# Two-layer trunk: recurrent mixing, top-k attention and gated feed-forward blocks

A Trainium2 kernel in Tile, and a series of changes to it. Each change is traced through the code, then its result is given.

The kernel keeps the activations `h` in SBUF and runs the stages of `STAGES` over the token ranges `A` and `B`. `Weights` streams the weight units from `wall` in the order of `plan`, rounds each to a high part in `whi` and forms the low part in `wlo` or loads it back from DRAM, and `mm3` accumulates three products in a PSUM bank. `Norm` sums squares per token, reduces them with matmuls against `ones`, takes the inverse root with `newton` and broadcasts it through PSUM. Generators stand for the main stage and the side chains; `run` and `early` interleave them by the modelled times of `Clock`, under `tc.manual_schedule()`. Tile supplies the semaphores and gives slots by tag, and `Pairs` hands out fourteen shared operand tiles by hand.

## The inputs

The reference program's inputs, by name, type and shape:

~~~text
x: float32 [1, 512, 1024]
meta: float32 [16, 1024]
norm_g: float32 [2, 3, 1024]
ffn_w_in: float32 [2, 2, 1024, 5632]
ffn_w_out: float32 [2, 2, 2816, 1024]
rk_mix: float32 [1, 6, 1024]
rk_w_r: float32 [1, 1024, 1024]
rk_w_k: float32 [1, 1024, 1024]
rk_w_v: float32 [1, 1024, 1024]
rk_w_o: float32 [1, 1024, 1024]
rk_w0: float32 [1, 1024]
rk_w1: float32 [1, 1024, 64]
rk_w2: float32 [1, 64, 1024]
rk_a0: float32 [1, 1024]
rk_a1: float32 [1, 1024, 64]
rk_a2: float32 [1, 64, 1024]
rk_g1: float32 [1, 1024, 160]
rk_g2: float32 [1, 160, 1024]
rk_k_k: float32 [1, 1024]
rk_k_a: float32 [1, 1024]
rk_r_k: float32 [1, 16, 64]
rk_lnx_g: float32 [1, 1024]
rk_lnx_b: float32 [1, 1024]
at_w_in: float32 [1, 1024, 2120]
at_q_g: float32 [1, 64]
at_k_g: float32 [1, 64]
at_w_o: float32 [1, 1024, 1024]
~~~

## The kernel

This version passes the check below. Parts that the changes do not touch are left out, as marked.

~~~python
import math
from contextlib import ExitStack, contextmanager
import numpy as np
import concourse.bass as bass
import concourse.tile as tile
from concourse import mybir
from concourse._compat import with_exitstack
F32 = mybir.dt.float32
F32R = mybir.dt.float32r
I32 = mybir.dt.int32
AF = mybir.ActivationFunctionType
OP = mybir.AluOpType
AX = mybir.AxisListType
D = 1024
DT = 8
T = 528
NMETA = 16
FF = 2816
FT = 22
NTOK = 512
A = (0, 272)
B = (272, 528)
QA = (16, 272)
QB = (272, 528)
EPS = 1e-6
BIG = 1e30
TOPK = 128
CH = 32
GROUPS = ((0, 6), (6, 12), (12, 18), (18, 22))
IDX_W = 584
KVQ_W = 512
NG, MIX, W0, A0, KK, KA, RK, LNG, LNB = 0, 48, 96, 104, 112, 120, 128, 136, 144
QG, OKA = 152, 154
NVEC = 162
EHALF = math.exp(-0.5)
UP = 17.0
FULL = {"pA": 2000.0, "pB": 1500.0, "f01a": 1500.0, "kvqA": 1500.0, "f10b": 1500.0, "f11a": 3000.0}
EVENTS_FIRST, EVENTS_EVERY = 17, 8
def blk(key, k, m):
    return (key, k, m * 128, (m + 1) * 128)
def first_tiles(f0, f1):
    return [(f, m) for f in range(f0, f0 + 3) for m in range(2)] + [(f, 2) for f in range(f0, f0 + 3)] + \
        [(f, m) for f in range(f0 + 3, f1) for m in range(3)]
# ... lines 44 to 58 left out
PHASE = [[[d] for d in range(6)] + [[6, 7]], [[0, 1]] + [[d] for d in range(2, 6)] + [[6, 7]]]
# ... lines 60 to 95 left out
def idx_blocks():
    return [("idx", d, g * 292, (g + 1) * 292) for g in range(2) for d in range(DT)]
def kvq_blocks():
    return [("kvq", d, g * KVQ_W, (g + 1) * KVQ_W) for g in range(3) for d in range(DT)]
def ao_blocks():
    return [blk("ao", d, m) for m in range(DT) for d in range(DT)]
SAVED, SAVE_FROM, SAVE_EVERY = 14, 25, 3
KEPT = range(4, 10)
AGAIN = range(2, 25, 2)
STAGES = (("ffn", 0, 0), ("proj",), ("ffn", 0, 0), ("out",), ("proj",), ("ffn", 0, 1), ("out",), ("ffn", 1, 0),
          ("ffn", 0, 1, (0, 2)), ("idx",), ("ffn", 0, 1, (2, 4)), ("kvq",), ("ffn", 1, 0), ("ao",), ("idx",), ("kvq",),
          ("ffn", 1, 1), ("ao",), ("ffn", 1, 1))
def plan(stages=STAGES):
    f = {"ffn": ffn_blocks, "proj": proj_blocks, "out": out_blocks, "idx": idx_blocks, "kvq": kvq_blocks,
         "ao": ao_blocks}
    units, width, projs, outs, ffns = [], 1024, [], [], []
    for name, *args in stages:
        if name in ("proj", "out"):
            (projs if name == "proj" else outs).append(len(units))
            width = 1024
        else:
            ffns.append(len(units))
        for piece in f[name](*args):
            w = piece[3] - piece[2]
            if not units or width + w > (512 if len(units) < 3 else 1024):
                units.append([])
                width = 0
            units[-1].append((piece, width))
            width += w
        if name in ("proj", "out"):
            width = 1024
    kind = {p + i: ("again", i) for p in projs for i in range(SAVED)}
    for p, k in zip(outs, ("keep", "again")):
        kind.update((p + i, (k, SAVED + i)) for i in KEPT)
    for p, k in ((1, "keep"), (ffns[1], "again")):
        kind.update((p + i, (k, 100 + i)) for i in AGAIN)
    assert all(units[1 + i] == units[ffns[1] + i] for i in AGAIN)
    order, early = [], 0
    for u, unit in enumerate(units):
        order.append((u, *kind.get(u, ("use", None))))
        if early < SAVED and u >= SAVE_FROM and (u - SAVE_FROM) % SAVE_EVERY == 0:
            order.append((projs[0] + early, "save", early))
            early += 1
    assert early == SAVED and order[-1][0] == len(units) - 1
    return units, order
def unit_width(u):
    (_, _, c0, c1), at = u[-1]
    return at + c1 - c0
def pack(units, mats):
    wall, c = np.empty(128 * sum(unit_width(u) for u in units), np.float32), 0
    for u in units:
# ... lines 147 to 152 left out
class Weights:
    def __init__(self, nc, pool, dram, wall, plan, raw_bufs, bufs, ahead):
        units, order = plan
        self.nc, self.pool, self.dram, self.wall = nc, pool, dram, wall
        self.units, self.kind, self.key = [units[u] for u, _, _ in order], [o[1] for o in order], [o[2] for o in order]
        self.raw_bufs, self.bufs, self.ahead = raw_bufs, bufs, ahead
        self.flat = [(i, p) for i, unit in enumerate(self.units) if self.kind[i] != "save" for p in unit]
        start = 128 * np.concatenate([[0], np.cumsum([unit_width(u) for u in units])])
        self.start = [start[u] for u, _, _ in order]
        self.pos = self.nraw = self.nhi = self.nlo = self.nback = 0
        self.raw, self.hi, self.lo, self.saved = {}, {}, {}, {}
    def load(self):
# ... lines 165 to 167 left out
        r = self.pool.tile([128, 1024], F32, name="wraw", bufs=self.raw_bufs)
# ... lines 169 to 171 left out
    def round(self, last):
        n = len(self.units)
        while self.nhi <= min(last, n - 1):
# ... lines 175 to 177 left out
            hi = self.pool.tile([128, 1024], F32R, name="whi", bufs=self.bufs)
# ... lines 179 to 181 left out
    def split(self, last):
        while self.nlo <= min(last, len(self.units) - 1):
            u = self.nlo
            self.round(u)
            self.back(u)
            r = self.raw.pop(u)
            w = r.shape[1]
            if self.kind[u] != "again":
                lo = self.pool.tile([128, 1024], F32R, name="wlo", bufs=self.bufs)
                self.nc.vector.tensor_sub(lo[:, :w], r, self.hi[u][:, :w].bitcast(F32))
                self.lo[u] = lo
            if self.kind[u] in ("save", "keep"):
                d = self.saved[self.key[u]] = self.dram.tile([128, 1024], F32, name=f"lo{self.key[u]}")
                self.nc.sync.dma_start(d, lo.bitcast(F32))
            self.nlo += 1
    def back(self, last):
        for u in range(self.nback, min(last + 1, len(self.units))):
            if self.kind[u] == "again":
                self.lo[u] = self.pool.tile([128, 1024], F32R, name="wlo", bufs=self.bufs)
                self.nc.sync.dma_start(self.lo[u].bitcast(F32), self.saved[self.key[u]])
            elif u > self.nlo:
                return
            self.nback = u + 1
    def prefetch(self, n):
        if self.pos < len(self.flat):
            self.split(self.flat[self.pos][0] + n)
    def take(self, piece):
        u, (p, at) = self.flat[self.pos]
        assert p == piece, (self.pos, p, piece)
        n = self.ahead + ("save" in self.kind[u + 1:u + 4])
        self.split(u + n)
        self.back(u + 3)
        if at >= 512:
            self.round(u + n + 1)
        self.pos += 1
        s = slice(at, at + piece[3] - piece[2])
        return self.hi[u][:, s], self.lo[u][:, s]
class Clock:
    PRICE = {"tensor": (2, 0.417), "vector": (75, 1.042), "scalar": (90, 0.834), "gpsimd": (90, 2.3)}
    SIGNAL, OWN = 250.0, 130.0
    DMA, DMA_ISSUE, DMA_BYTE = 2000.0, 60.0, 0.0031
    def __init__(self):
        self.t = dict.fromkeys((*self.PRICE, "sync", "dma"), 0.0)
        self.chain = self.table = None
        self.slot, self.seen, self.free, self.count, self.bufs = {}, {}, {}, {}, {}
    def tile(self, ap, bufs):
        x = ap.tensor
        k = self.count[x.tag] = self.count.get(x.tag, -1) + 1
        self.slot[x.name] = (x.tag, k % bufs)
        self.bufs[x.tag] = bufs
# ... lines 232 to 236 left out
    def when(self, engine, ap, write):
# ... lines 238 to 253 left out
        return t, list_, (write, p0, p1, c0, c1, engine)
    def late(self, out, *ins):
        if isinstance(out, str):
            tag, bufs = out, self.bufs.get(out, 1)
# ... lines 258 to 262 left out
    def add(self, engine, key, args, kw):
        aps = [a for a in (*args, *kw.values()) if hasattr(a, "tensor")]
        outs = [a for k, a in kw.items() if k in ("out", "accum_out")]
        outs += [] if "out" in kw else aps[:1]
        at = [self.when(engine, a, any(a is o for o in outs)) for a in aps]
        t = self.t
        start = max([t[engine]] + [x[0] for x in at])
        sizes = [int(np.prod(a.shape[1:])) for a in aps]
        if key == "dma_start":
            t[engine] = start + self.DMA_ISSUE
            t["dma"] = max(t["dma"], start) + 4 * sizes[0] * aps[0].shape[0] * self.DMA_BYTE
            end = max(t["dma"], start) + self.DMA
            at = [(x, l, (*p[:5], "dma")) for x, l, p in at]
        else:
            fixed, each = self.PRICE[engine]
            n = max(sizes)
            if engine == "tensor":
                n = max(sizes[0], aps[1].shape[-1])
                if aps[1].dtype == F32:
                    quarter = key == "matmul" and aps[1].shape[0] <= 64 and aps[1].shape[-1] <= 64
                    n *= 3 if quarter else 4 if key == "matmul" else 2
            table = next((a for a in args if a in (AF.Silu, AF.Exp, AF.Sigmoid)), None) if engine == "scalar" else None
            if table and table != self.table:
                self.table = table
                start += 1300
            end = t[engine] = start + fixed + n * each
            end += self.SIGNAL
            if self.chain and engine != "tensor":
                self.chain.ready = max(self.chain.ready, end)
        for _, list_, place in at:
            list_.append((end, *place))
            if len(list_) > 60:
                del list_[:30]
class Timed:
    def __init__(self, engine, name, clock):
        self.engine, self.name, self.clock = engine, name, clock
    def __getattr__(self, key):
# ... lines 300 to 305 left out
class Core:
    def __init__(self, nc, clock):
        for k in (*Clock.PRICE, "sync"):
            setattr(self, k, Timed(getattr(nc, k), k, clock))
class Pool:
    def __init__(self, pool, bufs, clock):
        self.pool, self.bufs, self.clock = pool, bufs, clock
    def tile(self, *args, **kw):
        t = self.pool.tile(*args, **kw)
        self.clock.tile(t, kw.get("bufs", self.bufs))
        return t
class Chain:
    def __init__(self, gen):
        self.gen, self.ready = gen, 0.0
class Lag:
    def __init__(self):
        self.queue = []
    def later(self, ticks, f):
        self.queue.append([ticks, f])
    def tick(self):
# ... lines 326 to 335 left out
class Split:
    def __init__(self, pool, n, r, name, bufs=1):
        self.t0 = r[0]
        self.hi = pool.tile([128, n, r[1] - r[0]], F32R, name=name + "_hi", bufs=bufs)
        self.lo = pool.tile([128, n, r[1] - r[0]], F32R, name=name + "_lo", bufs=bufs)
# ... lines 341 to 343 left out
class Pairs:
    def __init__(self, pool, n):
        self.pool, self.free = pool, list(range(n))
    def take(self):
        k = self.free.pop(0)
        return k, self.pool.tile([128, 2, 272], F32R, name=f"p{k}")
    def give(self, t):
        self.free.append(t[0])
class Rows:
    def __init__(self, pairs, r):
        self.pairs, self.t0, self.tiles = pairs, r[0], {}
    def at(self, k, r):
        if k not in self.tiles:
            self.tiles[k] = self.pairs.take()
        t = self.tiles[k][1]
        s = slice(r[0] - self.t0, r[1] - self.t0)
        return t[:, 0, s], t[:, 1, s]
    def give(self):
        for k in sorted(self.tiles):
            self.pairs.give(self.tiles.pop(k))
CST = (("ident", 128), ("bd", 128), ("mask", 64), ("reset", 297), ("hsel", 2), ("causal", 128), ("cos", 80),
       ("sin", 80))
def constants():
    c = {"ident": np.eye(128), "bd": np.kron(np.eye(2), np.ones((64, 64)))}
    s, t = np.arange(CH)[:, None], np.arange(CH)[None, :]
    c["mask"] = np.tile(np.concatenate([s < t, s <= t], 1), (4, 1))
    c["reset"] = np.tile((np.arange(297) % 33 != 0)[None, :], (128, 1))
    c["hsel"] = np.kron(np.eye(2), np.ones((64, 1)))
    c["causal"] = np.triu(np.full((128, 128), -BIG), 1)
    inv = np.float32(500000.0) ** (-np.arange(0, 16, 2, dtype=np.float32) / np.float32(16))
    pos = np.arange(128)[:, None] + np.array([0, 16, 144, 272, 400])[None, :]
    ang = np.tile(pos[:, :, None].astype(np.float32) * inv.astype(np.float32), 2)
    c["cos"] = np.cos(ang).reshape(128, 80)
    c["sin"] = np.sin(ang).reshape(128, 80)
    return np.concatenate([np.asarray(c[k], np.float32) for k, _ in CST], 1)
@with_exitstack
def trunk(ctx, tc, wall, plan, h0, vec, cstd, gqk, out, stop=None, gap=0.0, share=400.0, slack=200.0, fulls={}):
# ... lines 381 to 383 left out
    def tile_pool(name, bufs=1, **kw):
        with tc.tile_pool(name=name, bufs=bufs, **(kw if "space" in kw else dict(reuse_waits="tile", **kw))) as pool:
            yield Pool(pool, bufs, clock)
    consts = ctx.enter_context(tile_pool("consts"))
    wpool = ctx.enter_context(tile_pool("wpool"))
    work = ctx.enter_context(tile_pool("work", 2))
    psum = ctx.enter_context(tile_pool("psum", space=bass.MemoryType.PSUM))
    dram = ctx.enter_context(tile_pool("dram", space=bass.MemoryType.DRAM))
    ctx.enter_context(tc.manual_schedule())
    W = Weights(nc, wpool, dram, wall, plan, raw_bufs=4, bufs=4, ahead=2)
    h = consts.tile([128, DT, T], F32, name="h")
    def load_h(r, d0, d1):
        nc.sync.dma_start(h[:, d0:d1, r[0]:r[1]], h0[:, d0:d1, r[0]:r[1]])
# ... lines 397 to 403 left out
    vecs = consts.tile([128, NVEC], F32, name="vecs")
    nc.gpsimd.dma_start(vecs[:, :154], vec)
    cst = {}
    def load_constants(pool, *keys):
        c0 = 0
        for k, w in CST:
            if k in keys:
                cst[k] = pool.tile([128, w], F32, name=k)
# ... lines 412 to 417 left out
    ones = consts.tile([128, 128], F32, name="ones")
    nc.vector.memset(ones, 1.0 / D)
    small = consts.tile([128, 4], F32, name="small")
# ... lines 421 to 423 left out
    def col(c):
        return vecs[:, c:c + 1]
    def bank():
        return psum.tile([128, 512], F32, name="acc", bufs=4)
    def bbank(tag="bg"):
        return psum.tile([128, 512], F32, name=tag, bufs={"bg": 3, "ry": 1}[tag])
    def mm3(p, w, x, first, last):
        nc.tensor.matmul(p, w[0], x[0], start=first, stop=False)
        nc.tensor.matmul(p, w[0], x[1], start=False, stop=False)
        nc.tensor.matmul(p, w[1], x[0], start=False, stop=last)
    def split(hi, lo, src):
        nc.scalar.activation(hi, src, AF.Copy)
        nc.vector.tensor_sub(lo, src, hi.bitcast(F32))
    def newton(y, x, it, a):
        nc.vector.tensor_scalar(it, x.bitcast(I32), 1, None, op0=OP.logical_shift_right)
        nc.vector.tensor_scalar(y.bitcast(I32), it, -1.0, 1597463007.0, op0=OP.mult, op1=OP.add)
        for _ in range(3):
            nc.vector.tensor_mul(a, x, y)
            nc.vector.scalar_tensor_tensor(a, a, -0.5, y, op0=OP.mult, op1=OP.mult)
            nc.vector.scalar_tensor_tensor(y, a, 1.5, y, op0=OP.add, op1=OP.mult)
    class Norm:
        def __init__(self, i):
            self.gcol = NG + 8 * i
            self.ss, self.last, self.rstd = {}, {}, {}
        def add(self, d, r, lag=None):
            n = r[1] - r[0]
            hs = h[:, d, r[0]:r[1]]
            def square():
                if d == 0 or d == DT - 1:
                    t = work.tile([128, 272], F32, name="last" if d else "ss", bufs=2)
                    (self.last if d else self.ss)[r] = t
                else:
                    t = work.tile([128, 272], F32, name="tb", bufs=4)
                nc.scalar.activation(t[:, :n], hs, AF.Square)
                if 0 < d < DT - 1:
                    add = lambda: nc.vector.tensor_add(self.ss[r][:, :n], self.ss[r][:, :n], t[:, :n])
                    lag.later(1, add) if lag else add()
            lag.later(1, square) if lag else square()
        def stat(self, r, keep=True):
            if r in self.rstd:
                return None
            n = r[1] - r[0]
            q = 68 if n == 272 else 128
            nq = n // q
            p = bbank()
            for i, src in enumerate((self.ss[r], self.last[r])):
                for j in range(nq):
                    nc.tensor.matmul(p[:q, j:j + 1], src[:, j * q:j * q + q], ones[:, 0:1],
                                     start=i == j == 0, stop=i == 1, skip_group_check=True)
            st = work.tile([128, 3, 4], F32, name="nst", bufs=1)
            it = work.tile([128, 4], I32, name="nsti", bufs=1)
            x, y, a = (st[:q, j, :nq] for j in range(3))
            nc.vector.tensor_scalar(x, p[:q, :nq], EPS, None, op0=OP.add)
            newton(y, x, it[:q, :nq], a)
            def spread():
                p = bbank()
                for j in range(nq):
                    nc.tensor.matmul(p[:, j * q:j * q + q], y[:, j:j + 1].to_broadcast([q, 128]), ident[:q, :q],
                                     start=True, stop=True)
                self.rstd[r] = p
                if keep:
                    self.rstd[r] = work.tile([128, 272], F32, name="rstd", bufs=2)
                    nc.scalar.activation(self.rstd[r][:, :n], p[:, :n], AF.Copy)
# ... lines 487 to 494 left out
        def steps(self, X, r):
            n = r[1] - r[0]
            ts = {}
            for d in range(DT + 1):
                if d < DT:
                    ts[d] = work.tile([128, 288], F32, name="tb", bufs=4)
                    self.apply(d, r, ts[d][:, :n])
                if d:
                    split(*X.at(d - 1, r), ts[d - 1][:, :n])
                if d in (2, 4):
                    W.prefetch(d // 2)
                yield
# ... lines 507 to 515 left out
    def residual(m, r, p, c):
        s = slice(*r)
        nc.vector.scalar_tensor_tensor(h[:, m, s], p, c, h[:, m, s], op0=OP.mult, op1=OP.add)
    def ffn(l, j, r, X, HID, nxt=None, done=None, groups=(0, 4), norm=None, xdone=None, tanh=False):
# ... lines 520 to 522 left out
        def gate_up(pg, pu, f):
            g = work.tile([128, 288], F32, name="ta")
            t = work.tile([128, 288], F32, name="tb", bufs=4)
# ... lines 526 to 532 left out
            elif tanh:
# ... lines 534 to 536 left out
                nc.scalar.activation(g[:, :n], pg[:, :n], AF.Tanh, scale=0.5)
                lag.later(1, double)
            else:
                nc.scalar.activation(g[:, :n], pg[:, :n], AF.Silu)
                lag.later(1, lambda: nc.vector.tensor_mul(t[:, :n], g[:, :n], pu[:, :n]))
            lag.later(2, lambda: nc.scalar.activation(hi, t[:, :n], AF.Copy))
            lag.later(3, lambda: nc.vector.tensor_sub(lo, t[:, :n], hi.bitcast(F32)))
        def finish(m, p, last):
            residual(m, r, p[:, :n], 0.25 if tanh else 0.5)
            if last and nxt:
                nxt.add(m, r, lag)
            if last and done:
                done(m, r)
        for g in range(*groups):
            f0, f1 = GROUPS[g]
# ... lines 552 to 618 left out
    def step(c):
# ... lines 620 to 628 left out
        return x is not None
    def run(main, name=""):
        full = fulls.get(name, FULL.get(name, 3000.0))
        for need in main:
            stuck = []
            while need:
                c = min((c for c in chains if c not in stuck), key=lambda c: c.ready, default=None)
                if c is None or max(c.ready, clock.t["tensor"]) + slack > clock.late(*need):
                    break
                if not step(c):
                    stuck.append(c)
            end = clock.t["tensor"] + share
            stuck = []
            while clock.t["tensor"] < end and max(clock.t["vector"], clock.t["scalar"]) < clock.t["tensor"] + full:
                c = next((c for c in chains if c not in stuck and c.ready + gap <= clock.t["tensor"]), None)
                if c is None:
                    break
                if not step(c):
                    stuck.append(c)
    def drain():
        stuck = []
        while chains:
            c = min((c for c in chains if c not in stuck), key=lambda c: c.ready)
            clock.t["tensor"] = max(clock.t["tensor"], c.ready)
            stuck = [] if step(c) else stuck + [c]
    def early(main, norm, r, at=12, X=None, start=0, every=4, apart=0):
        steps = spread = None
        due = 10 ** 6
        own = Chain(None)
        def mine(f, *a):
            clock.chain = own
            x = f(*a)
            clock.chain = None
            return x
        for i, c in enumerate(main):
            if i == at:
                spread = mine(norm.stat, r)
            elif i > at + apart and spread and own.ready + gap < clock.t["tensor"]:
                spread = mine(spread)
                due = i + 3
            if X and i >= start and i > at and not spread and (own.ready - 800 <= clock.t["tensor"] or i >= due):
                steps = steps or norm.steps(X(), r)
                mine(next, steps, None)
                due = i + every
            yield c
        if spread:
            spread()
        if X:
            steps = steps or norm.steps(X(), r)
            for _ in steps:
                pass
    class Range:
        def __init__(self, r):
            self.r = r
            self.pad = 16 if r == A else 0
            self.n = r[1] - r[0] + self.pad
            self.nch = self.n // CH
            self.have = set()
            self.parts = [(0, 8, 32), (8, 9, 16)] if self.pad else [(0, 8, 32)]
            self.L, self.T = {}, {}
        def spread(self, dst, p, f, **kw):
            nc.scalar.activation(dst[:, :8], chunks(p[:, :256]), f, **kw)
            if self.pad:
                nc.scalar.activation(dst[:, 8, :self.pad], p[:, 256:], f, **kw)
    hnlast = consts.tile([128, DT, 1], F32, name="hnlast")
    def chunks(ap):
        return ap.rearrange("p (c t) -> p c t", t=CH)
    def proj(R, norm, pairs, core, ahead):
        r, pad, nch = R.r, R.pad, R.nch
        n = R.n - pad
        hn2 = [core.tile([128, 4, 1 + 288], F32, name="ynat", bufs=2) for _ in range(2)]
# ... lines 700 to 707 left out
        xx = [core.tile([128, 4, 288], F32, name="bu", bufs=2) for _ in range(2)]
        xm, slot, late = {}, {}, []
        def mix(i, d):
            x = work.tile([128, 288], F32, name="tb", bufs=4)
            nc.vector.scalar_tensor_tensor(x[:, :n], xx[d // 4][:, d % 4, :n], col(MIX + 8 * i + d),
                                           hn[d][:, 1:1 + n], op0=OP.mult, op1=OP.add)
            slot[i, d] = pairs.take()
            hi, lo = (slot[i, d][1][:, j, :n] for j in range(2))
            def make():
                nc.scalar.activation(hi, x[:, :n], AF.Copy)
                nc.gpsimd.tensor_tensor(lo, x[:, :n], hi.bitcast(F32), op=OP.subtract)
                xm[i, d] = hi, lo
            if late:
                late.pop()()
            late.append(make)
            if not queue:
                late.pop()()
        queue = [(i, d) for i in (2, 1, 4, 3, 0, 5) for d in range(DT)]
        def done(i, *ds):
            for d in ds:
                pairs.give(slot.pop((i, d)))
        def mixes(k):
            while k and queue and pairs.free:
                i, d = queue.pop(0)
                if i == 2:
                    norm.apply(d, r, hn[d][:, 1:1 + n])
                    nc.vector.tensor_sub(xx[d // 4][:, d % 4, :n], hn[d][:, 0:n], hn[d][:, 1:1 + n])
                mix(i, d)
                if i == 2 and pad and d % 4 == 3:
                    nc.scalar.activation(hnlast[:, d - 3:d + 1], hn2[d // 4][:, :, n:n + 1], AF.Copy)
                k -= 1
        def need(i, d):
            while (i, d) not in xm:
                if pairs.free and queue:
                    mixes(1)
                else:
                    late.pop()()
            return xm[i, d]
        R.AR = core.tile([128, DT, 9, 2, CH], F32, name="AR")
        R.BKV = core.tile([128, DT, 9, 3, CH], F32, name="BKV")
        pa_ = core.tile([128, 2, DT, 297], F32, name="gm")
        R.P = pa_[:, 0].rearrange("p m (c t) -> p m c t", t=33)
        R.a = pa_[:, 1]
        R.sg = core.tile([128, 2, 288], F32, name="sg")
        nc.gpsimd.memset(R.P[:, :, :, 0:1], 0.0)
        lslot = pairs.take()
        xw, xa = (lslot[1][:, j, :n] for j in range(2))
        if pad:
            for t in (R.AR[:, :, 8, 1, pad:], R.BKV[:, :, 8, 1:3, pad:], R.P[:, :, 8, 1 + pad:], R.a[:, :, n:288]):
                nc.gpsimd.memset(t, 0.0)
        for _ in range(3):
            mixes(1)
# ... lines 760 to 764 left out
        def lora_end(key, p):
            x, src = (xw if key == "lw" else xa), p[:, :n]
            if key == "lw":
                t = work.tile([128, 288], F32, name="ta")
# ... lines 769 to 772 left out
        def decay(m):
# ... lines 774 to 780 left out
            nc.vector.tensor_tensor_scan(y, cst["reset"][:, :33 * nch], y, 0.0, op0=OP.mult, op1=OP.add)
        def powers(kind, i):
            ms = slice(4 * i, 4 * i + 4)
            if kind == "E":
# ... lines 785 to 791 left out
        for kind, *st in proj_steps():
            if kind == "d":
# ... lines 794 to 805 left out
                if g:
                    done(mixof[key], *ds)
                    mixes(len(ds))
                yield
            elif kind == "lora":
                key, d = st
                if d == 0:
                    pl = key, bbank("ry" if key == "lw" else "bg")
                mm3(pl[1][:, :n], W.take(blk(key, d, 0)), need(mixof[key], d), d == 0, d == DT - 1)
                done(mixof[key], d)
                mixes(1)
                if d == DT - 1:
# ... lines 818 to 824 left out
            elif kind in "EP":
                powers(kind, st[0])
            else:
                d = st[0]
                pg = pg or (bank(), bank())
                x = need(5, d)
                for m in range(2):
                    mm3(pg[m][:, :n], W.take(blk("g1", d, m)), x, d == 0, d == DT - 1)
                done(5, d)
                if d >= 2:
                    next(ahead)
                if d == DT - 1:
                    for i, k in ((0, 128), (1, 64)):
                        nc.scalar.activation(R.sg[:k, i, :n], pg[i][:k, :n], AF.Sigmoid)
                yield
        R.have.add("all")
    def prep(R, core):
        n, nch = R.n, R.nch
        q = 96 if R.pad else 128
        nq = n // q
        expand = core.tile([128, 1024], F32R, name="prod")
        e16 = (ident[:, c:c + 16].unsqueeze(2).to_broadcast([128, 16, 64]) for c in (0, 32))
        nc.vector.tensor_tensor(expand.rearrange("p (h e) -> p h e", e=64), *e16, op=OP.add)
        def pieces(m, p):
# ... lines 849 to 851 left out
            kk = work.tile([128, 288], F32, name="pa", bufs=1)[:, :n]
            t = work.tile([128, 288], F32, name="pb", bufs=1)[:, :n]
            kc, tk = chunks(kk), chunks(t)
            P = R.P[:, m, :nch, 1:33]
# ... lines 856 to 860 left out
            z = work.tile([128, 288], F32, name="pz", bufs=1)[:, :n]
# ... lines 862 to 871 left out
        def squares(m):
            t = work.tile([128, 288], F32, name="pa" if m % 2 else "pb", bufs=1)[:, :n]
# ... lines 874 to 878 left out
        for m in range(DT):
            nxt = squares(m + 1) if m < DT - 1 else None
            yield 0 if m else 3000
            for i in range(nq):
                nc.tensor.matmul(pv[:q, i, 2 * m:2 * m + 2], t[:, i * q:(i + 1) * q], cst["hsel"],
                                 start=True, stop=True)
            t = nxt
        ss = work.tile([128, 3, 16], F32, name="kss", bufs=1)[:q, :nq]
        rn = work.tile([128, 3, 16], F32, name="krn", bufs=1)[:q, :nq]
        nc.vector.tensor_scalar(ss, pv[:q], 1e-24, None, op0=OP.max)
        it = work.tile([128, 3, 16], I32, name="kri", bufs=1)[:q, :nq]
        a2 = work.tile([128, 3, 16], F32, name="kra", bufs=1)[:q, :nq]
        newton(rn, ss, it, a2)
        yield 0
        prt = bbank()
        for i in range(nq):
            nc.tensor.transpose(prt[:16, i * q:(i + 1) * q], rn[:, i], ident[:q, :q])
        rt = core.tile([128, 288], F32R, name="rs")
        nc.gpsimd.memset(rt.bitcast(F32), 0.0)
        nc.scalar.activation(rt[:16, :n], prt[:16, :n], AF.Copy)
        nc.vector.tensor_sub(rt[32:48, :n], prt[:16, :n], rt[:16, :n].bitcast(F32))
# ... lines 900 to 916 left out
    def lmat(R, core):
        R.G = core.tile([128, 9, DT, 64], F32, name="gm")
        for c in range(R.nch):
# ... lines 920 to 927 left out
            if c == c0:
                R.L[i], R.T[i] = (dram.tile([2, c1 - c0, 8, CH, CH], F32, name=f"{n}{c1 - c0}") for n in "LT")
# ... lines 930 to 938 left out
    def inverse(R, core):
        def load(i):
            c0, c1, nt = R.parts[i]
            k = 16 * (c1 - c0)
            if nt == CH:
                L = core.tile([128, CH, CH], F32, name="ynat", bufs=2)
            else:
                L = work.tile([128, 288], F32, name="pz", bufs=1)[:, :nt * nt].rearrange("p (s t) -> p s t", t=nt)
# ... lines 947 to 952 left out
        for i, (c0, c1, nt) in enumerate(R.parts):
            while ("L", i) not in R.have:
                yield None
            L = nxt or load(i)
            k = 16 * (c1 - c0)
            pr = core.tile([128, 1024], F32, name="prod")
            if nt == CH:
                TT = core.tile([128, CH, CH], F32, name="ynat", bufs=2)
            else:
                TT = pr[:, 512:512 + nt * nt].rearrange("p (s t) -> p s t", t=nt)
# ... lines 963 to 987 left out
    def scan(R, core, S):
        def tiles():
            bu = core.tile([128, 2, DT, 64], F32, name="bu", bufs=2)
# ... lines 991 to 1006 left out
        for c in range(R.nch):
# ... lines 1008 to 1022 left out
            rs = core.tile([128, DT, 64], F32, name="rs")
# ... lines 1024 to 1063 left out
            if q == 0:
                ynat = core.tile([128, 16, 64], F32, name="ynat", bufs=2)
# ... lines 1066 to 1075 left out
    def bonus(R, c0, k):
        n = CH * k
        def rk(m):
            both = work.tile([128, 288], F32, name="pb" if m % 4 else "pa", bufs=1)
# ... lines 1080 to 1097 left out
    def post(R, core, y, c0, k):
        n = CH * k
        st = work.tile([128, 4, 16], F32, name="st", bufs=1)
        it = work.tile([128, 16], I32, name="sti", bufs=1)
        sq = core.tile([128, 16, 64], F32, name="prod")
# ... lines 1103 to 1108 left out
        yield 0
        nc.vector.tensor_reduce(va, sq[:n], axis=AX.X, op=OP.add)
        nc.vector.tensor_scalar(va, va, 1.0 / 64, 64e-5, op0=OP.mult, op1=OP.add)
        newton(rs, va, it[:n], tt)
        yield 0
        nc.vector.tensor_mul(y[:n], y[:n], b3(rs))
        while ("bonus", c0) not in R.have:
            yield None
        yield 0
        for m0 in range(0, DT, 4):
            yield "bg", y[:n]
            p = bbank()
            pq = p.rearrange("p (m t) -> p m t", t=128)
# ... lines 1122 to 1128 left out
    def core_work(R, core, S):
        def first():
            while ("wk", DT - 1) not in R.have:
                yield None
            R.PC = core.tile([128, 9, DT, 1], F32, name="PC")
            yield from prep(R, core)
            while "all" not in R.have:
                yield None
            yield from lmat(R, core)
# ... lines 1138 to 1157 left out
    def outproj(R, pairs, nxt, last=None):
        r = R.r
        n = R.n - R.pad
        shi, slo = (t for _, t in R.gates)
        xs, slot = {}, {}
        def gate(m):
            p = bbank()
            mm3(p[:, :n], W.take(blk("g2", 0, m)), (shi[:, 0, :n], slo[:, 0, :n]), True, False)
            w = W.take(blk("g2", 1, m))
            nc.tensor.matmul(p[:, :n], w[0], shi[:, 1, :n], start=False, stop=False)
            nc.tensor.matmul(p[:, :n], w[1], slo[:, 1, :n], start=False, stop=True)
            t = work.tile([128, 288], F32, name="tb", bufs=4)
            y = R.AR[:, m, :, 1]
            nc.vector.scalar_tensor_tensor(chunks(t[:, :256]), y[:, :8], col(LNB + m), chunks(p[:, :256]),
                                           op0=OP.add, op1=OP.mult)
            if R.pad:
                nc.vector.scalar_tensor_tensor(t[:, 256:n], y[:, 8, :R.pad], col(LNB + m), p[:, 256:n],
                                               op0=OP.add, op1=OP.mult)
            slot[m] = pairs.take()
            xs[m] = [slot[m][1][:, j, :n] for j in range(2)]
            split(*xs[m], t[:, :n])
        def end(m, p):
            residual(m, r, p[:, :n], 1.0)
            nxt.add(m, r)
        for m in range(3):
            gate(m)
            yield
        ps = [bank() for _ in range(3)]
        for d in range(DT):
            if d + 3 < DT:
                gate(d + 3)
            if d + 3 == DT - 1:
                for t in R.gates:
                    pairs.give(t)
                if last:
                    last()
            for m in range(3):
                mm3(ps[m][:, :n], W.take(blk("wo", d, m)), xs[d], d == 0, d == DT - 1)
            yield
        for m in range(3):
            end(m, ps[m])
        for m in range(3, DT):
            p = bank()
            for d in range(DT):
                mm3(p[:, :n], W.take(blk("wo", d, m)), xs[d], d == 0, d == DT - 1)
                if m == DT - 1:
                    pairs.give(slot[d])
                yield
            end(m, p)
    norms = [Norm(i) for i in range(6)]
    def first(main):
        for i, c in enumerate(main):
            if i % 4 == 0 and 4 <= i // 4 < 4 + DT:
                norms[0].add(i // 4 - 4, B)
            yield c
    def ffn_stage(l, j, r, nxt, name, X=None, steps=None, other=None, xdone=None):
        norm = norms[3 * l + 2 * j]
        if other:
            X = Rows(pairs, r)
# ... lines 1217 to 1225 left out
        HID = Rows(pairs, r)
        def free():
            X.give()
            return xdone if xdone else iter(())
        main = ffn(l, j, r, X, HID, nxt, norm=norm if other else None, xdone=free)
        run(early(first(main), *other, at=64) if other else main, name)
        HID.give()
    def ahead(X, norm, r):
        norm.stat(r, keep=False)
        yield from norm.steps(X, r)
    def joined():
        main = proj(RB, norms[1], pairs, core, stepsA)
        for i, c in enumerate(early(outproj(RA, pairs, norms[2]), norms[1], B, at=6, apart=4)):
            if i in (27, 31, 35):
                assert B in norms[1].rstd
                next(main)
            yield c
        yield from early(main, norms[2], A, at=100, apart=16)
    mid, right = ExitStack(), ExitStack()
    pairs = Pairs(right.enter_context(tile_pool("pairs", side="right")), 14)
    core = mid.enter_context(tile_pool("core"))
    load_constants(core, "bd", "mask", "reset", "hsel")
    bd, mask = cst["bd"], cst["mask"]
    S = core.tile([128, DT, 64], F32, name="S")
    nc.gpsimd.memset(S, 0.0)
    RA, RB = Range(A), Range(B)
    ffn_stage(0, 0, A, norms[1], "f00a", other=(norms[0], B))
    core_work(RA, core, S)
    XB, XA = Rows(pairs, B), Rows(pairs, A)
# ... lines 1255 to 1262 left out
    XS = {}
    xa = []
    def after():
        mid.close()
        xa.append(ctx.enter_context(tile_pool("xq")))
        XS["xa"] = Split(xa[0], DT, A, "xa")
    def first_x(main):
        steps = None
        for i, c in enumerate(main):
            if i == 12:
                steps = norms[3].steps(XS["xa"], A)
            if i >= 15 and i % 4 == 3 and A in norms[3].rstd:
                next(steps, None)
            yield c
        for _ in steps:
            pass
    run(early(first_x(outproj(RB, pairs, norms[2], after)), norms[3], A, at=6, apart=4))
    right.close()
    xq = xa[0]
    hid = ctx.enter_context(tile_pool("hid"))
    at = ctx.enter_context(tile_pool("at"))
    def x_of(r, name):
        def make():
            XS[name] = Split(xq, DT, r, name)
            return XS[name]
        return make
    def hid_of(r):
        return Split(hid, 6, r, "hid")
    run(early(ffn(1, 0, A, XS["xa"], hid_of(A), norms[4]), norms[2], B, X=x_of(B, "xb"), start=240))
    HB = hid_of(B)
# ... lines 1293 to 1296 left out
    TOK = [(0, 16), (16, 144), (144, 272), (272, 400), (400, 528)]
    load_constants(at, "causal", "cos", "sin")
    gb = work.tile([128, 288], F32, name="pa", bufs=1)[:, :128].rearrange("p (a b) -> p a b", b=64)
    nc.gpsimd.dma_start(gb, gqk.rearrange("(o a) b -> o a b", o=1).broadcast_to([128, 2, 64]))
    turns = {}
    for q in ("cos", "sin"):
        turns[2, q] = cst[q].rearrange("p (i e) -> p i e", e=16)
        for w in range(2):
            turns[w, q] = at.tile([128, 5, 16], F32, name=f"{q}{w}")
            nc.vector.tensor_tensor(turns[w, q], turns[2, q], gb[:, w:w + 1, 0:16].to_broadcast([128, 5, 16]),
                                    op=OP.mult)
    kT = at.tile([128, 4, T], F32R, name="kT")
    kiT = at.tile([128, T], F32R, name="kiT")
    V = at.tile([128, 5, 256], F32, name="V")
    nc.gpsimd.memset(V[:, 0], 0.0)
    qi = {}
    wi = at.tile([128, 4, 8], F32, name="wi")
# ... lines 1314 to 1321 left out
    def stacked(name, bufs, x, c=None):
        xd = at.tile([128, 4, 2, 64], F32, name=name + "d", bufs=1)
# ... lines 1324 to 1330 left out
        q = at.tile([128, 2, 4, 128], F32R, name=name, bufs=bufs)
# ... lines 1332 to 1338 left out
    def rope(x, nh, k, i, which):
# ... lines 1340 to 1342 left out
        t = work.tile([128, 288], F32, name="pa", bufs=1)
# ... lines 1344 to 1372 left out
    def idx_heads(i, QI):
# ... lines 1374 to 1384 left out
        if i:
            qi[i - 1] = at.tile([128, 512], F32, name=f"qi{i % 2}")
            nc.scalar.activation(qi[i - 1], q[:, 0:512], AF.Copy)
    def segments(Wd):
        return [(0, Wd)] if Wd <= 512 else [(0, Wd // 2), (Wd // 2, Wd)]
    bias = {}
    def select(i):
        Wd = 144 + 128 * i
        sc = at.tile([128, T], F32, name="sc", bufs=1)
# ... lines 1394 to 1409 left out
        wk = at.tile([128, T], F32, name="rel", bufs=1)
        m8 = at.tile([128, 8], F32, name="m8", bufs=1)
# ... lines 1412 to 1416 left out
        b = at.tile([128, T], F32, name=f"bias{i % 2}")
# ... lines 1418 to 1421 left out
    def heads(g, xs):
        nh, which = (8, 0) if g else (4, 1)
        nt = len(xs)
        st = at.tile([128, 3, 24], F32, name="qst", bufs=1)
        it = at.tile([128, 24], I32, name="qsti", bufs=1)
        ss, rs, tt = (st[:, j, :nt * nh] for j in range(3))
        v3 = lambda ap: ap.rearrange("p (h e) -> p h e", e=64)
        if not g:
            nc.gpsimd.memset(ss, 1.0)
        for j, (i, x) in enumerate(xs.items()):
            k = TOK[i][1] - TOK[i][0]
            sq = bbank()
            nc.scalar.activation(sq[:k, :64 * nh], x[:k, :64 * nh], AF.Square)
            nc.vector.tensor_reduce(ss[:k, j * nh:j * nh + nh], v3(sq[:k, :64 * nh]), axis=AX.X, op=OP.add)
            yield -500
        nc.vector.tensor_scalar(ss, ss, 1.0 / 64, EPS, op0=OP.mult, op1=OP.add)
        newton(rs, ss, it[:, :nt * nh], tt)
        yield -1000
        for j, (i, x) in enumerate(xs.items()):
            k = TOK[i][1] - TOK[i][0]
            xv = v3(x[:k, :64 * nh])
            nc.vector.tensor_tensor(xv, xv, rs[:k, j * nh:j * nh + nh].unsqueeze(2).to_broadcast([k, nh, 64]),
                                    op=OP.mult)
            rope(x[:, :64 * nh], nh, k, i, which)
            if g:
                qx[i, g - 1] = x
# ... lines 1448 to 1450 left out
            else:
                kd = at.tile([128, 4, 2, 64], F32, name="kd", bufs=1)
# ... lines 1453 to 1461 left out
    def kvq(X, toks):
        for g in range(3):
# ... lines 1464 to 1475 left out
            for i in tl:
                k = TOK[i][1] - TOK[i][0]
                xs[i] = at.tile([128, 512], F32, name="q", bufs=4) if g else at.tile([128, 256], F32, name="k", bufs=3)
# ... lines 1479 to 1484 left out
    def attend(i, XO):
# ... lines 1486 to 1488 left out
        sm = at.tile([128, 16], F32, name="sm", bufs=1)
        pr, pt, po = {}, {}, {}
        def logits(c):
# ... lines 1492 to 1496 left out
            for o in (0, 1):
                pr[2 * c + o] = at.tile([128, T], F32, name="pr", bufs=4)
                mn[o] = at.tile([128, 2], F32, name="mn", bufs=4)
# ... lines 1500 to 1523 left out
        def turn(hh):
            if hh % 4 == 0:
                pt[hh // 4] = at.tile([128, 5, 4, 128], F32, name="pt", bufs=1)
# ... lines 1527 to 1576 left out
    def chain(*gs):
        for g in gs:
            yield from g
# ... lines 1580 to 1582 left out
    XO = {}
# ... lines 1584 to 1605 left out
    def tiles_of(toks):
        t = at.tile([128, 5, 4, 128], F32, name="pt", bufs=1).rearrange("p a b c -> p (a b c)")
        return {i: t[:, 640 * j:640 * j + 640] for j, i in enumerate(toks)}
    QI = tiles_of((1, 2, 0))
# ... lines 1610 to 1618 left out
    QI = tiles_of((3, 4))
# ... lines 1620 to 1626 left out
    X = x_of(QB, "xa")()
    run(ao(XO[QB], QB, norms[5], X))
    run(ffn(1, 1, QB, X, hid_of(QB), None, done=write, norm=norms[5]))
def lay_out(i):
    f = {k: np.asarray(v) for k, v in i.items()}
    def cols(a):
        return a.reshape(-1, DT, 128).transpose(2, 0, 1).reshape(128, -1)
    def qk_gain(a):
        return np.tile(np.concatenate([np.ones(16, np.float32), a[0, 16:]]), 2)[:, None]
    def pad(a, rows, width, c0=0):
        z = np.zeros((rows, width), np.float32)
        z[:a.shape[0], c0:c0 + a.shape[1]] = a
# ... lines 1639 to 1662 left out
def kernel(**inputs):
# ... lines 1664 to 1669 left out
    ap = {k: nc.dram_tensor(k, v.shape, F32, kind="ExternalInput").ap() for k, v in arrays.items()}
    out = nc.dram_tensor("out", (128, DT, NTOK), F32, kind="ExternalOutput").ap()
# ... lines 1672 to 1677 left out
~~~

## The check

Each version is built for the chip and then run in the instruction-level simulator with its race detector on. The run must end, and the outputs must be finite and agree with the reference within bounds. A version can fail by a data race (a PSUM bank conflict among them), a semaphore race, a deadlock, NaN or inf, wrong values, a read of memory that it has not written, or a refusal by the build. The simulator fills memory that was never written with NaN and refuses most reads of bytes that still belong to an earlier tile. Tile gives a tile its slot at its first write; tiles of one tag take their slots in the order in which the code first writes them, while other ready work may be reordered; a deadlock over slots is found when the kernel is built.

## Change 1, to the kernel above

~~~diff
--- before.py
+++ after.py
@@ -441,9 +441,10 @@
             nc.vector.tensor_mul(a, x, y)
             nc.vector.scalar_tensor_tensor(a, a, -0.5, y, op0=OP.mult, op1=OP.mult)
             nc.vector.scalar_tensor_tensor(y, a, 1.5, y, op0=OP.add, op1=OP.mult)
+            yield -500
     class Norm:
-        def __init__(self, i):
-            self.gcol = NG + 8 * i
+        def __init__(self, i, tag="bg"):
+            self.gcol, self.tag = NG + 8 * i, tag
             self.ss, self.last, self.rstd = {}, {}, {}
         def add(self, d, r, lag=None):
             n = r[1] - r[0]
@@ -539,8 +540,8 @@
             else:
                 nc.scalar.activation(g[:, :n], pg[:, :n], AF.Silu)
                 lag.later(1, lambda: nc.vector.tensor_mul(t[:, :n], g[:, :n], pu[:, :n]))
-            lag.later(2, lambda: nc.scalar.activation(hi, t[:, :n], AF.Copy))
-            lag.later(3, lambda: nc.vector.tensor_sub(lo, t[:, :n], hi.bitcast(F32)))
+            lag.later(2 + tanh, lambda: nc.scalar.activation(hi, t[:, :n], AF.Copy))
+            lag.later(3 + tanh, lambda: nc.vector.tensor_sub(lo, t[:, :n], hi.bitcast(F32)))
         def finish(m, p, last):
             residual(m, r, p[:, :n], 0.25 if tanh else 0.5)
             if last and nxt:
@@ -713,15 +714,17 @@
                                            hn[d][:, 1:1 + n], op0=OP.mult, op1=OP.add)
             slot[i, d] = pairs.take()
             hi, lo = (slot[i, d][1][:, j, :n] for j in range(2))
-            def make():
-                nc.scalar.activation(hi, x[:, :n], AF.Copy)
-                nc.gpsimd.tensor_tensor(lo, x[:, :n], hi.bitcast(F32), op=OP.subtract)
+            def lower():
+                nc.vector.tensor_sub(lo, x[:, :n], hi.bitcast(F32))
                 xm[i, d] = hi, lo
-            if late:
-                late.pop()()
-            late.append(make)
-            if not queue:
-                late.pop()()
+            advance()
+            late.append([lambda: nc.scalar.activation(hi, x[:, :n], AF.Copy), lower])
+            while late and not queue:
+                advance()
+        def advance():
+            for steps in late:
+                steps.pop(0)()
+            late[:] = [steps for steps in late if steps]
         queue = [(i, d) for i in (2, 1, 4, 3, 0, 5) for d in range(DT)]
         def done(i, *ds):
             for d in ds:
@@ -738,10 +741,10 @@
                 k -= 1
         def need(i, d):
             while (i, d) not in xm:
-                if pairs.free and queue:
+                if (i, d) in slot:
+                    advance()
+                else:
                     mixes(1)
-                else:
-                    late.pop()()
             return xm[i, d]
         R.AR = core.tile([128, DT, 9, 2, CH], F32, name="AR")
         R.BKV = core.tile([128, DT, 9, 3, CH], F32, name="BKV")
@@ -749,6 +752,7 @@
         R.P = pa_[:, 0].rearrange("p m (c t) -> p m c t", t=33)
         R.a = pa_[:, 1]
         R.sg = core.tile([128, 2, 288], F32, name="sg")
+        nc.scalar.activation(R.sg[:, 0, 0:1], down, AF.Sigmoid)
         nc.gpsimd.memset(R.P[:, :, :, 0:1], 0.0)
         lslot = pairs.take()
         xw, xa = (lslot[1][:, j, :n] for j in range(2))
@@ -806,6 +810,8 @@
                 if g:
                     done(mixof[key], *ds)
                     mixes(len(ds))
+                    if not queue and pairs.free:
+                        next(ahead)
                 yield
             elif kind == "lora":
                 key, d = st
@@ -830,12 +836,12 @@
                 x = need(5, d)
                 for m in range(2):
                     mm3(pg[m][:, :n], W.take(blk("g1", d, m)), x, d == 0, d == DT - 1)
-                done(5, d)
-                if d >= 2:
-                    next(ahead)
                 if d == DT - 1:
                     for i, k in ((0, 128), (1, 64)):
                         nc.scalar.activation(R.sg[:k, i, :n], pg[i][:k, :n], AF.Sigmoid)
+                done(5, d)
+                if pairs.free:
+                    next(ahead, None)
                 yield
         R.have.add("all")
     def prep(R, core):
@@ -888,7 +894,7 @@
         nc.vector.tensor_scalar(ss, pv[:q], 1e-24, None, op0=OP.max)
         it = work.tile([128, 3, 16], I32, name="kri", bufs=1)[:q, :nq]
         a2 = work.tile([128, 3, 16], F32, name="kra", bufs=1)[:q, :nq]
-        newton(rn, ss, it, a2)
+        yield from newton(rn, ss, it, a2)
         yield 0
         prt = bbank()
         for i in range(nq):
@@ -1109,7 +1115,8 @@
         yield 0
         nc.vector.tensor_reduce(va, sq[:n], axis=AX.X, op=OP.add)
         nc.vector.tensor_scalar(va, va, 1.0 / 64, 64e-5, op0=OP.mult, op1=OP.add)
-        newton(rs, va, it[:n], tt)
+        for _ in newton(rs, va, it[:n], tt):
+            pass
         yield 0
         nc.vector.tensor_mul(y[:n], y[:n], b3(rs))
         while ("bonus", c0) not in R.have:
@@ -1204,7 +1211,7 @@
                     pairs.give(slot[d])
                 yield
             end(m, p)
-    norms = [Norm(i) for i in range(6)]
+    norms = [Norm(i, "ry" if i == 2 else "bg") for i in range(6)]
     def first(main):
         for i, c in enumerate(main):
             if i % 4 == 0 and 4 <= i // 4 < 4 + DT:
@@ -1235,7 +1242,7 @@
         yield from norm.steps(X, r)
     def joined():
         main = proj(RB, norms[1], pairs, core, stepsA)
-        for i, c in enumerate(early(outproj(RA, pairs, norms[2]), norms[1], B, at=6, apart=4)):
+        for i, c in enumerate(early(outproj(RA, pairs, norms[2]), norms[1], B, at=9, apart=4)):
             if i in (27, 31, 35):
                 assert B in norms[1].rstd
                 next(main)
@@ -1276,7 +1283,7 @@
             yield c
         for _ in steps:
             pass
-    run(early(first_x(outproj(RB, pairs, norms[2], after)), norms[3], A, at=6, apart=4))
+    run(early(first_x(outproj(RB, pairs, norms[2], after)), norms[3], A, at=9, apart=4))
     right.close()
     xq = xa[0]
     hid = ctx.enter_context(tile_pool("hid"))
@@ -1435,7 +1442,7 @@
             nc.vector.tensor_reduce(ss[:k, j * nh:j * nh + nh], v3(sq[:k, :64 * nh]), axis=AX.X, op=OP.add)
             yield -500
         nc.vector.tensor_scalar(ss, ss, 1.0 / 64, EPS, op0=OP.mult, op1=OP.add)
-        newton(rs, ss, it[:, :nt * nh], tt)
+        yield from newton(rs, ss, it[:, :nt * nh], tt)
         yield -1000
         for j, (i, x) in enumerate(xs.items()):
             k = TOK[i][1] - TOK[i][0]
~~~

The change makes newton a generator that yields after each iteration, stages the mix rounding through advance() with its subtraction on the vector engine, and moves several calls of next(ahead) and starts of norm statistics. Two things are to be checked: whether every caller of newton, Norm.stat included, runs its body before y is read, and whether need(i, d) returns only once lower has filled xm[i, d].

With `yield -500` inside its loop, `newton` is a generator function. A call only builds an object; its first instruction is issued when something draws from it. `prep` and `heads` draw with `yield from newton(...)`, and `post` draws with `for _ in newton(rs, va, it[:n], tt):`. `Norm.stat` keeps the bare statement `newton(y, x, it[:q, :nq], a)`, so there the object is dropped and nothing is issued.

In `stat` the tile `nst` has three rows of four floats for x, y and a. `nc.vector.tensor_scalar(x, p[:q, :nq], EPS, None, op0=OP.add)` writes row 0. Row 1 has no writer other than `newton`. `spread` then passes `y[:, j:j + 1].to_broadcast([q, 128])` to its matmul.

As for the mixes, `lower` is the only printed place that sets `xm[i, d]`, after its `tensor_sub`, and `need` loops `while (i, d) not in xm`, so it cannot return sooner. The first `spread` reads a row of `nst` that was never written; a chip would take stale bytes as the inverse root.

Verdict: it reads memory that it has not written, or goes out of bounds.

Result: the version read memory that it had not written, or went out of bounds.

~~~text
RuntimeError: Attempt to read data for sbuf tensor nst_347 (id: 65) accessed memory that's uninitialized
~~~

## Change 2, to the kernel above

This one passes the check and is taken as given; a later change starts from it.

~~~diff
--- before.py
+++ after.py
@@ -441,9 +441,10 @@
             nc.vector.tensor_mul(a, x, y)
             nc.vector.scalar_tensor_tensor(a, a, -0.5, y, op0=OP.mult, op1=OP.mult)
             nc.vector.scalar_tensor_tensor(y, a, 1.5, y, op0=OP.add, op1=OP.mult)
+            yield -500
     class Norm:
-        def __init__(self, i):
-            self.gcol = NG + 8 * i
+        def __init__(self, i, tag="bg"):
+            self.gcol, self.tag = NG + 8 * i, tag
             self.ss, self.last, self.rstd = {}, {}, {}
         def add(self, d, r, lag=None):
             n = r[1] - r[0]
@@ -465,7 +466,7 @@
             n = r[1] - r[0]
             q = 68 if n == 272 else 128
             nq = n // q
-            p = bbank()
+            p = bbank(self.tag)
             for i, src in enumerate((self.ss[r], self.last[r])):
                 for j in range(nq):
                     nc.tensor.matmul(p[:q, j:j + 1], src[:, j * q:j * q + q], ones[:, 0:1],
@@ -474,9 +475,10 @@
             it = work.tile([128, 4], I32, name="nsti", bufs=1)
             x, y, a = (st[:q, j, :nq] for j in range(3))
             nc.vector.tensor_scalar(x, p[:q, :nq], EPS, None, op0=OP.add)
-            newton(y, x, it[:q, :nq], a)
+            for _ in newton(y, x, it[:q, :nq], a):
+                pass
             def spread():
-                p = bbank()
+                p = bbank(self.tag)
                 for j in range(nq):
                     nc.tensor.matmul(p[:, j * q:j * q + q], y[:, j:j + 1].to_broadcast([q, 128]), ident[:q, :q],
                                      start=True, stop=True)
@@ -539,8 +541,8 @@
             else:
                 nc.scalar.activation(g[:, :n], pg[:, :n], AF.Silu)
                 lag.later(1, lambda: nc.vector.tensor_mul(t[:, :n], g[:, :n], pu[:, :n]))
-            lag.later(2, lambda: nc.scalar.activation(hi, t[:, :n], AF.Copy))
-            lag.later(3, lambda: nc.vector.tensor_sub(lo, t[:, :n], hi.bitcast(F32)))
+            lag.later(2 + tanh, lambda: nc.scalar.activation(hi, t[:, :n], AF.Copy))
+            lag.later(3 + tanh, lambda: nc.vector.tensor_sub(lo, t[:, :n], hi.bitcast(F32)))
         def finish(m, p, last):
             residual(m, r, p[:, :n], 0.25 if tanh else 0.5)
             if last and nxt:
@@ -713,15 +715,17 @@
                                            hn[d][:, 1:1 + n], op0=OP.mult, op1=OP.add)
             slot[i, d] = pairs.take()
             hi, lo = (slot[i, d][1][:, j, :n] for j in range(2))
-            def make():
-                nc.scalar.activation(hi, x[:, :n], AF.Copy)
-                nc.gpsimd.tensor_tensor(lo, x[:, :n], hi.bitcast(F32), op=OP.subtract)
+            def lower():
+                nc.vector.tensor_sub(lo, x[:, :n], hi.bitcast(F32))
                 xm[i, d] = hi, lo
-            if late:
-                late.pop()()
-            late.append(make)
-            if not queue:
-                late.pop()()
+            advance()
+            late.append([lambda: nc.scalar.activation(hi, x[:, :n], AF.Copy), lower])
+            while late and not queue:
+                advance()
+        def advance():
+            for steps in late:
+                steps.pop(0)()
+            late[:] = [steps for steps in late if steps]
         queue = [(i, d) for i in (2, 1, 4, 3, 0, 5) for d in range(DT)]
         def done(i, *ds):
             for d in ds:
@@ -806,6 +810,8 @@
                 if g:
                     done(mixof[key], *ds)
                     mixes(len(ds))
+                    if not queue and pairs.free:
+                        next(ahead)
                 yield
             elif kind == "lora":
                 key, d = st
@@ -830,12 +836,12 @@
                 x = need(5, d)
                 for m in range(2):
                     mm3(pg[m][:, :n], W.take(blk("g1", d, m)), x, d == 0, d == DT - 1)
-                done(5, d)
-                if d >= 2:
-                    next(ahead)
                 if d == DT - 1:
                     for i, k in ((0, 128), (1, 64)):
                         nc.scalar.activation(R.sg[:k, i, :n], pg[i][:k, :n], AF.Sigmoid)
+                done(5, d)
+                if pairs.free:
+                    next(ahead, None)
                 yield
         R.have.add("all")
     def prep(R, core):
@@ -888,7 +894,7 @@
         nc.vector.tensor_scalar(ss, pv[:q], 1e-24, None, op0=OP.max)
         it = work.tile([128, 3, 16], I32, name="kri", bufs=1)[:q, :nq]
         a2 = work.tile([128, 3, 16], F32, name="kra", bufs=1)[:q, :nq]
-        newton(rn, ss, it, a2)
+        yield from newton(rn, ss, it, a2)
         yield 0
         prt = bbank()
         for i in range(nq):
@@ -1109,7 +1115,8 @@
         yield 0
         nc.vector.tensor_reduce(va, sq[:n], axis=AX.X, op=OP.add)
         nc.vector.tensor_scalar(va, va, 1.0 / 64, 64e-5, op0=OP.mult, op1=OP.add)
-        newton(rs, va, it[:n], tt)
+        for _ in newton(rs, va, it[:n], tt):
+            pass
         yield 0
         nc.vector.tensor_mul(y[:n], y[:n], b3(rs))
         while ("bonus", c0) not in R.have:
@@ -1204,7 +1211,7 @@
                     pairs.give(slot[d])
                 yield
             end(m, p)
-    norms = [Norm(i) for i in range(6)]
+    norms = [Norm(i, "ry" if i == 2 else "bg") for i in range(6)]
     def first(main):
         for i, c in enumerate(main):
             if i % 4 == 0 and 4 <= i // 4 < 4 + DT:
@@ -1235,7 +1242,7 @@
         yield from norm.steps(X, r)
     def joined():
         main = proj(RB, norms[1], pairs, core, stepsA)
-        for i, c in enumerate(early(outproj(RA, pairs, norms[2]), norms[1], B, at=6, apart=4)):
+        for i, c in enumerate(early(outproj(RA, pairs, norms[2]), norms[1], B, at=9, apart=4)):
             if i in (27, 31, 35):
                 assert B in norms[1].rstd
                 next(main)
@@ -1276,7 +1283,7 @@
             yield c
         for _ in steps:
             pass
-    run(early(first_x(outproj(RB, pairs, norms[2], after)), norms[3], A, at=6, apart=4))
+    run(early(first_x(outproj(RB, pairs, norms[2], after)), norms[3], A, at=9, apart=4))
     right.close()
     xq = xa[0]
     hid = ctx.enter_context(tile_pool("hid"))
@@ -1435,7 +1442,7 @@
             nc.vector.tensor_reduce(ss[:k, j * nh:j * nh + nh], v3(sq[:k, :64 * nh]), axis=AX.X, op=OP.add)
             yield -500
         nc.vector.tensor_scalar(ss, ss, 1.0 / 64, EPS, op0=OP.mult, op1=OP.add)
-        newton(rs, ss, it[:, :nt * nh], tt)
+        yield from newton(rs, ss, it[:, :nt * nh], tt)
         yield -1000
         for j, (i, x) in enumerate(xs.items()):
             k = TOK[i][1] - TOK[i][0]
~~~

## Change 3, to the kernel above

~~~diff
--- before.py
+++ after.py
@@ -122,17 +122,12 @@
                 width = 0
             units[-1].append((piece, width))
             width += w
-        if name in ("proj", "out"):
+        if name == "proj":
             width = 1024
-    kind = {p + i: ("again", i) for p in projs for i in range(SAVED)}
-    for p, k in zip(outs, ("keep", "again")):
-        kind.update((p + i, (k, SAVED + i)) for i in KEPT)
-    for p, k in ((1, "keep"), (ffns[1], "again")):
-        kind.update((p + i, (k, 100 + i)) for i in AGAIN)
-    assert all(units[1 + i] == units[ffns[1] + i] for i in AGAIN)
+    saved = {p + i: i for p in projs for i in range(SAVED)}
     order, early = [], 0
     for u, unit in enumerate(units):
-        order.append((u, *kind.get(u, ("use", None))))
+        order.append((u, "again" if u in saved else "use", saved.get(u)))
         if early < SAVED and u >= SAVE_FROM and (u - SAVE_FROM) % SAVE_EVERY == 0:
             order.append((projs[0] + early, "save", early))
             early += 1
@@ -190,7 +185,7 @@
                 lo = self.pool.tile([128, 1024], F32R, name="wlo", bufs=self.bufs)
                 self.nc.vector.tensor_sub(lo[:, :w], r, self.hi[u][:, :w].bitcast(F32))
                 self.lo[u] = lo
-            if self.kind[u] in ("save", "keep"):
+            if self.kind[u] == "save":
                 d = self.saved[self.key[u]] = self.dram.tile([128, 1024], F32, name=f"lo{self.key[u]}")
                 self.nc.sync.dma_start(d, lo.bitcast(F32))
             self.nlo += 1
@@ -362,13 +357,17 @@
         for k in sorted(self.tiles):
             self.pairs.give(self.tiles.pop(k))
 CST = (("ident", 128), ("bd", 128), ("mask", 64), ("reset", 297), ("hsel", 2), ("causal", 128), ("cos", 80),
-       ("sin", 80))
+       ("sin", 80), ("expand", 1024))
+CST_EXPAND = sum(w for k, w in CST if k != "expand")
 def constants():
     c = {"ident": np.eye(128), "bd": np.kron(np.eye(2), np.ones((64, 64)))}
     s, t = np.arange(CH)[:, None], np.arange(CH)[None, :]
     c["mask"] = np.tile(np.concatenate([s < t, s <= t], 1), (4, 1))
     c["reset"] = np.tile((np.arange(297) % 33 != 0)[None, :], (128, 1))
     c["hsel"] = np.kron(np.eye(2), np.ones((64, 1)))
+    e = np.zeros((128, 1024))
+    e[:16] = np.kron(np.eye(16), np.ones((1, 64)))
+    c["expand"] = e
     c["causal"] = np.triu(np.full((128, 128), -BIG), 1)
     inv = np.float32(500000.0) ** (-np.arange(0, 16, 2, dtype=np.float32) / np.float32(16))
     pos = np.arange(128)[:, None] + np.array([0, 16, 144, 272, 400])[None, :]
@@ -466,10 +465,10 @@
             q = 68 if n == 272 else 128
             nq = n // q
             p = bbank()
-            for i, src in enumerate((self.ss[r], self.last[r])):
+            for src, c in ((self.ss[r], 0), (self.last[r], 4)):
                 for j in range(nq):
-                    nc.tensor.matmul(p[:q, j:j + 1], src[:, j * q:j * q + q], ones[:, 0:1],
-                                     start=i == j == 0, stop=i == 1, skip_group_check=True)
+                    nc.tensor.matmul(p[:q, c + j:c + j + 1], src[:, j * q:j * q + q], ones[:, 0:1],
+                                     start=True, stop=True)
             st = work.tile([128, 3, 4], F32, name="nst", bufs=1)
             it = work.tile([128, 4], I32, name="nsti", bufs=1)
             x, y, a = (st[:q, j, :nq] for j in range(3))
~~~

The change drops the "keep" units and the ffn and out reuse, lets units run past an "out" stage, adds an "expand" constant, and gives the two sums in Norm.stat separate PSUM columns. Two things are to be checked: whether plan's units still match the order of W.take with each "again" key saved earlier, and whether x in Norm.stat covers both self.ss and self.last.

`saved` marks the first fourteen units of each proj stage, and the part of the loop that puts fourteen "save" entries into `order` is untouched. A proj stage sets `width = 1024` at its start, so both cut their pieces alike. An "out" stage takes 80 blocks of 128 columns, ten full units, so without the reset after it the next stage still starts a new unit; `flat` and `start` come from the same `units`, and `take` asserts `p == piece`. "expand" stands last in `CST`, so no earlier column moves. This place holds.

`square` puts d = 0 into `self.ss[r]`, adds d = 1 to 6 there, and puts d = 7 into `self.last[r]`. The new loop sends the first to columns 0 to nq - 1 and the second to columns from 4, each with `start=True`. The Trainium skill's PSUM page says that such a start clears bits, not data, so both sums stand side by side.

The next reader is still `p[:q, :nq]`, with nq 4 or 2. Columns from 4 have no reader. The mean square covers 896 of 1024 channels, and each inverse root is too large, by about sqrt(8/7) for evenly spread channels.

Verdict: it gives wrong values.

Result: the version gave wrong values.

~~~text
output 0 (1, 512, 1024): relative error 2.797e-01 (under 2e-2 is asked for); farthest at (0, 247, 981): 2.7424867153167725 for -1.5544264316558838
~~~

## Change 4, on top of change 2

This one passes the check and is taken as given; a later change starts from it.

~~~diff
--- before.py
+++ after.py
@@ -742,10 +742,10 @@
                 k -= 1
         def need(i, d):
             while (i, d) not in xm:
-                if pairs.free and queue:
+                if (i, d) in slot:
+                    advance()
+                else:
                     mixes(1)
-                else:
-                    late.pop()()
             return xm[i, d]
         R.AR = core.tile([128, DT, 9, 2, CH], F32, name="AR")
         R.BKV = core.tile([128, DT, 9, 3, CH], F32, name="BKV")
@@ -753,6 +753,7 @@
         R.P = pa_[:, 0].rearrange("p m (c t) -> p m c t", t=33)
         R.a = pa_[:, 1]
         R.sg = core.tile([128, 2, 288], F32, name="sg")
+        nc.scalar.activation(R.sg[:, 0, 0:1], down, AF.Sigmoid)
         nc.gpsimd.memset(R.P[:, :, :, 0:1], 0.0)
         lslot = pairs.take()
         xw, xa = (lslot[1][:, j, :n] for j in range(2))
~~~

## Change 5, on top of change 4

~~~diff
--- before.py
+++ after.py
@@ -1284,7 +1284,7 @@
             yield c
         for _ in steps:
             pass
-    run(early(first_x(outproj(RB, pairs, norms[2], after)), norms[3], A, at=9, apart=4))
+    run(early(first_x(outproj(RB, pairs, norms[2], after)), norms[3], A, at=6, apart=4))
     right.close()
     xq = xa[0]
     hid = ctx.enter_context(tile_pool("hid"))
@@ -1443,7 +1443,7 @@
             nc.vector.tensor_reduce(ss[:k, j * nh:j * nh + nh], v3(sq[:k, :64 * nh]), axis=AX.X, op=OP.add)
             yield -500
         nc.vector.tensor_scalar(ss, ss, 1.0 / 64, EPS, op0=OP.mult, op1=OP.add)
-        yield from newton(rs, ss, it[:, :nt * nh], tt)
+        newton(rs, ss, it[:, :nt * nh], tt)
         yield -1000
         for j, (i, x) in enumerate(xs.items()):
             k = TOK[i][1] - TOK[i][0]
~~~

The change starts the norms[3] statistics at step 6 of the second outproj instead of step 9, and replaces the yield from around newton in heads with a plain call. Two things are to be checked: whether norms[3].rstd for A and XS["xa"] are ready when first_x draws its steps, and whether rs in heads is written before the tensor_tensor that multiplies by it.

`outproj` yields three times for its first gates and then once for each d, so, counted from 0, d = 4 ends with yield 7. Before that yield `last()`, here `after`, sets `XS["xa"]`, which `first_x` first uses at `i == 12`. The call `norms[3].steps(...)` there only builds a generator. Its draws inside the loop, from step 15 on, are guarded by `A in norms[3].rstd`, so a start of the statistics at 6 leaves them behind the spread; the draws left for the end have no guard, but the kernel above, which passes, also starts at 6. This place holds.

In the version it starts from, `newton` has `yield -500` in its loop and is a generator. The bare `newton(rs, ss, it[:, :nt * nh], tt)` builds an object and issues nothing. In `qst`, ss is row 0, rs row 1 and tt row 2. The `memset`, `tensor_reduce` and `tensor_scalar` write row 0 alone.

`nc.vector.tensor_tensor(xv, xv, rs[:k, ...` then reads row 1. The pool `at` is opened after `mid.close()` and `right.close()`, in space that earlier pools used. Row 1 was never written, so its bytes still belong to an earlier tile, and a chip would scale the heads by leftovers.

Verdict: it reads memory that it has not written, or goes out of bounds.

Result: the version read memory that it had not written, or went out of bounds.

~~~text
RuntimeError: Attempt to read data for sbuf tensor qst_19192 (id: 2206) accessed memory that's potentially conflicting with
  - p0_13396 (line 314, id: 1508)
~~~

## Change 6, to the kernel above

~~~diff
--- before.py
+++ after.py
@@ -108,13 +108,11 @@
 def plan(stages=STAGES):
     f = {"ffn": ffn_blocks, "proj": proj_blocks, "out": out_blocks, "idx": idx_blocks, "kvq": kvq_blocks,
          "ao": ao_blocks}
-    units, width, projs, outs, ffns = [], 1024, [], [], []
+    units, width, projs, outs = [], 1024, [], []
     for name, *args in stages:
         if name in ("proj", "out"):
             (projs if name == "proj" else outs).append(len(units))
             width = 1024
-        else:
-            ffns.append(len(units))
         for piece in f[name](*args):
             w = piece[3] - piece[2]
             if not units or width + w > (512 if len(units) < 3 else 1024):
@@ -127,9 +125,6 @@
     kind = {p + i: ("again", i) for p in projs for i in range(SAVED)}
     for p, k in zip(outs, ("keep", "again")):
         kind.update((p + i, (k, SAVED + i)) for i in KEPT)
-    for p, k in ((1, "keep"), (ffns[1], "again")):
-        kind.update((p + i, (k, 100 + i)) for i in AGAIN)
-    assert all(units[1 + i] == units[ffns[1] + i] for i in AGAIN)
     order, early = [], 0
     for u, unit in enumerate(units):
         order.append((u, *kind.get(u, ("use", None))))
~~~

The change removes the ffns list and the "keep" and "again" marks of the AGAIN ffn units, so that split computes their low parts each time. Two things are to be checked: whether every key that back() still loads was stored in self.saved by an earlier unit, and whether wlo tiles are first written in an order that its four slots can serve.

The marks that stay are "again" with keys 0 to 13 on both proj stages and with keys 18 to 23 on units 4 to 9 of the second out stage. The "save" entries for 0 to 13 follow u = 25, 28 and so on to 64. The first ffn stage has 8 × 3 × 2816 columns, at 1024 or fewer per unit at least 66 units, so all fourteen precede the first proj. Keys 18 to 23 are stored by "keep" in the first out stage. The twelve keys 100 + i lose their stores and their loads together.

`round(u)` and `self.raw.pop(u)` run for every kind, so the added `tensor_sub` has its input. `split` writes `wlo` for unit `nlo` and then advances. `take` calls `back(u + 3)` only after `nlo` has reached at least u + 3 or the end of the order, so `back` never passes an unwritten earlier unit, and first writes go in unit order.

At unit u the tiles reach u + 3: four, as many as `bufs`. A slot for u + 3 can come from u - 1, whose readers were all issued before.

Verdict: it passes the check.

Result: the version passed the check.
